# A change to a kernel

A Trainium2 kernel in Tile. Each change is traced through the code before it is run; then its result is given, and at the end why.

## The inputs

From the reference program:

~~~python
D_MODEL = 2048
BATCH = 1
SEQ = 512
DEPTH = 1
GRID_W = 64
CTX_LEN = 256
D_HGRN = 1024
HGRN_HEADS = 8
HGRN_HEAD_DIM = D_HGRN // HGRN_HEADS
CHUNK = 64
D_POOL = 512
POOL_WINDOWS = (2, 4, 8, 16)
POOL_GROUP = D_POOL // len(POOL_WINDOWS)
D_CONV = 512
D_FF = 5632
D_IN = 5 * D_HGRN + D_POOL + 3 * D_CONV
ALPHA = (2 * DEPTH) ** 0.25
BETA = (8 * DEPTH) ** -0.25
EPS = 1e-6
F_MIN = 1e-30
F32 = jnp.float32
kernel_name = 'hybrid_hgrn2_pool_shortconv_dit'
_first_inputs = setup_inputs
_narrow_inputs = setup_inputs
_drawn_inputs = setup_inputs
def setup_inputs(seed: int = 0):
    key = jax.random.key(seed)
    ks = iter(jax.random.split(key, 24))
    def nrm(shape, s):
        return s * jax.random.normal(next(ks), shape, F32)
    D = D_MODEL
    return {
        'x': nrm((BATCH, SEQ, D), 1.0),
        'c': nrm((BATCH, D), 1.0),
        'ctx': nrm((BATCH, CTX_LEN, D), 1.0),
        'c_ctx': nrm((D,), 1.0),
        'w_ada': nrm((DEPTH, D, 6 * D), 0.5 * D ** -0.5),
        'b_ada': nrm((DEPTH, 6 * D), 0.01),
        'w_in': nrm((DEPTH, D, D_IN), D ** -0.5),
        'lb_logits': nrm((2, DEPTH, D_HGRN), 0.5),
        'hgrn_norm_w': 1.0 + nrm((DEPTH, D_HGRN), 0.02),
        'pool_w': nrm((DEPTH, len(POOL_WINDOWS), POOL_GROUP, POOL_GROUP), POOL_GROUP ** -0.5),
        'pool_scale': 1.0 + nrm((DEPTH, D_POOL), 0.1),
        'conv_w': nrm((DEPTH, 3, D_CONV), 3 ** -0.5),
        'w_out': nrm((DEPTH, D, D), BETA * D ** -0.5),
        'ln1_g': 1.0 + nrm((DEPTH, D), 0.02),
        'ln1_b': nrm((DEPTH, D), 0.02),
        'w_up': nrm((DEPTH, D, 2 * D_FF), D ** -0.5),
        'ffn_conv_w': nrm((DEPTH, 3, D_FF), 3 ** -0.5),
        'ffn_conv_b': nrm((DEPTH, D_FF), 0.01),
        'w_down': nrm((DEPTH, D_FF, D), BETA * D_FF ** -0.5),
        'ln2_g': 1.0 + nrm((DEPTH, D), 0.02),
        'ln2_b': nrm((DEPTH, D), 0.02),
    }
def setup_inputs(seed=0):
    import zlib
    import numpy as np
    out = dict(_first_inputs(seed))
    spreads = {}
    factors = {'ctx': 29.852,
     'c_ctx': 8.0,
     'b_ada': 8.0,
     'hgrn_norm_w': 167.369,
     'pool_scale': 30.467,
     'ln1_g': 22.132,
     'ln1_b': 21.603,
     'ffn_conv_b': 200.0,
     'ln2_g': 23.742,
     'ln2_b': 24.108,
     'w_up': 3.088,
     'ffn_conv_w': 3.788,
     'w_down': 3.095}
    for name, (base, spread) in spreads.items():
        noise = np.random.default_rng([zlib.crc32(name.encode()), seed]).standard_normal(out[name].shape)
        drawn = base * np.exp(spread * noise) if base else spread * noise
        out[name] = jnp.asarray(drawn.astype(out[name].dtype))
    for name, factor in factors.items():
        out[name] = (out[name] * factor).astype(out[name].dtype)
    return out
def setup_inputs(seed=0):
    out = dict(_narrow_inputs(seed))
    wider = {'hgrn_norm_w': 3.13, 'pool_scale': 3.13, 'conv_w': 6.85, 'ln2_g': 3.21, 'ln2_b': 3.18}
    for name, times in wider.items():
        mean = out[name].mean()
        out[name] = (mean + times * (out[name] - mean)).astype(out[name].dtype)
    return out
def setup_inputs(seed=0):
    import zlib
    import numpy as np
    out = dict(_drawn_inputs(seed))
    spreads = {}
    factors = {}
    for name, (base, spread) in spreads.items():
        noise = np.random.default_rng([zlib.crc32(name.encode()), seed]).standard_normal(out[name].shape)
        drawn = base * np.exp(spread * noise) if base else spread * noise
        out[name] = jnp.asarray(drawn.astype(out[name].dtype))
    for name, factor in factors.items():
        out[name] = (out[name] * factor).astype(out[name].dtype)
    return out
~~~

## The kernel

This version passes the check below. Parts that the changes do not touch are left out, as marked.

~~~python
from contextlib import ExitStack
import numpy as np
import concourse.bass as bass
import concourse.tile as tile
from concourse import mybir
from concourse.masks import make_identity
F32 = mybir.dt.float32
F32R = mybir.dt.float32r
U8 = mybir.dt.uint8
AF = mybir.ActivationFunctionType
ALU = mybir.AluOpType
PSUM = bass.MemoryType.PSUM
P = 128
D = 2048
KT = D // P
L = 512
LC = 256
NTT = L // P
H = 8
DH = 1024
DFF = 5632
NFF = DFF // P
ALPHA = 2.0 ** 0.25
EPS = 1e-6
F_MIN = 1e-30
LEVELS = (1, 2, 4, 8, 16, 32, 64)
POOL_WINDOWS = (2, 4, 8, 16)
ADA_BLOCKS = (1, 1, 2, 4, 4, 4)
K_BLOCKS = (1, 1, 2, 4, 4, 4)
AHEAD = 600
SPLIT_PAIRS = 3
PORTIONS = (14, 14, 12, 4)
def vw(ap, dims, off=0):
    return bass.AP(tensor=ap.tensor, offset=ap.offset + off,
                   ap=[list(ap.ap[0])] + [list(d) for d in dims])
def host_constants():
    i = np.arange(P)
    masks = np.zeros((P, 7, P), np.float32)
    masks[:, 0] = i[:, None] == i[None]
    for n, m in enumerate(LEVELS[1:]):
        masks[:, n + 1] = ((i[:, None] // (2 * m)) == (i[None] // (2 * m))) & (
            (i[:, None] // m) != (i[None] // m))
    sel = np.zeros((P, 8), np.float32)
    for g in range(4):
# ... lines 45 to 49 left out
    t = np.arange(64)
    inv = np.zeros((P, 4, 64), np.float32)
    for g, w in enumerate(POOL_WINDOWS):
        cnt = np.minimum(t + w // 2, 64) - np.maximum(t - w // 2, 0)
        inv[:, g] = (1.0 / cnt.astype(np.float32))[None]
    return {"k_masks": masks, "k_sel": sel, "k_inv": inv}
class Kernel:
    def __init__(self, ctx, tc, I, out):
        self.tc, self.nc, self.I, self.out = tc, tc.nc, I, out
        self.ctx = ctx
        self.persist = ctx.enter_context(tc.tile_pool(name="persist", bufs=1))
        self.ps = ctx.enter_context(tc.tile_pool(name="ps", bufs=1, space=PSUM))
        self.ahead = 0
    def mmbank(self, name, dt=F32):
        return self.ps.tile([P, 512], dt, name=name, tag="mm", bufs=5)
    def glbank(self, name):
        return self.ps.tile([P, 512], F32, name=name, tag="gl", bufs=3)
    def a2(self, name, dt=F32R, n=512):
        return self.persist.tile([P, n], dt, name=name, tag="a2", bufs=34)
    def wload(self, name, src, n, cols, split=True, lo_engine=None):
        nc = self.nc
        with self.tc.high_priority(offset=self.ahead):
            raw = self.persist.tile([P, n, cols], F32, name=f"wr_{name}", tag="wr", bufs=3)
            nc.sync.dma_start(out=raw, in_=src.rearrange("(k p) c -> p k c", p=P))
            if not split:
                return raw
            hi = self.persist.tile([P, n, cols], F32R, name=f"wh_{name}", tag="wh", bufs=2)
            lo = self.persist.tile([P, n, cols], F32R, name=f"wl_{name}", tag="wl", bufs=2)
            nc.scalar.copy(out=hi, in_=raw)
            (lo_engine or nc.vector).tensor_tensor(out=lo, in0=raw, in1=hi.bitcast(F32), op=ALU.subtract)
        return hi, lo
    def mm3(self, out, st, mv, start, stop):
        mm = self.nc.tensor.matmul
        mm(out=out, lhsT=st[0], rhs=mv[0], start=start, stop=False)
        mm(out=out, lhsT=st[0], rhs=mv[1], start=False, stop=False)
        mm(out=out, lhsT=st[1], rhs=mv[0], start=False, stop=stop)
    def rstd(self, pool, var_ap, name, tag, n=1, scale=None):
        nc = self.nc
        t = pool.tile([P, n], F32, name=f"{name}_e", tag=f"{tag}_e", bufs=2)
        if scale is None:
            nc.vector.tensor_scalar(out=t, in0=var_ap, scalar1=EPS, scalar2=None, op0=ALU.add)
        else:
            nc.vector.tensor_scalar(out=t, in0=var_ap, scalar1=scale, scalar2=EPS,
                                    op0=ALU.mult, op1=ALU.add)
        r = pool.tile([P, n], F32, name=f"{name}_r", tag=f"{tag}_r", bufs=2)
        nc.gpsimd.tensor_tensor(out=r, in0=t, in1=self.mhalf[:, 0:n], op=ALU.pow)
        return r
    def affine(self, y, mv, r, g, b):
        nc = self.nc
        nc.vector.scalar_tensor_tensor(out=y, in0=y, scalar=mv[:, 0:1], in1=g, op0=ALU.subtract, op1=ALU.mult)
        nc.vector.scalar_tensor_tensor(out=y, in0=y, scalar=r, in1=b, op0=ALU.mult, op1=ALU.add)
    def setup(self):
        nc, I, pp = self.nc, self.I, self.persist
        self.ident = pp.tile([P, P], F32, name="ident")
        make_identity(nc, self.ident)
        self.ones = pp.tile([P, 32], F32, name="ones")
        nc.vector.memset(self.ones, 1.0)
        self.ones_r = pp.tile([P, P], F32R, name="ones_r")
        nc.scalar.copy(out=self.ones_r, in_=vw(self.ones[:, :], [[0, 4], [1, 32]]))
        self.mhalf = pp.tile([P, 4], F32, name="mhalf")
        nc.vector.memset(self.mhalf, -0.5)
        self.zero = pp.tile([P, 1], F32, name="zero")
        nc.vector.memset(self.zero, 0.0)
        self.cols = {}
    def columns(self, pool, parts, name):
        nc = self.nc
        n = sum(a.shape[0] for _, a in parts)
        rows = pool.tile([n, P], F32, name=f"rows_{name}", tag="rows", bufs=1)
        o = 0
        for _, a in parts:
# ... lines 120 to 123 left out
        col = self.persist.tile([P, n], F32, name=f"col_{name}")
# ... lines 125 to 129 left out
    def setup_columns1(self, pool):
        nc, I, pp = self.nc, self.I, self.persist
# ... lines 132 to 137 left out
        sg = pool.tile([P, 2 * KT], F32, name="sg_c")
        nc.scalar.activation(out=sg, in_=cc, func=AF.Sigmoid)
        self.csil = pp.tile([P, 2 * KT], F32, name="csil")
        nc.vector.tensor_tensor(out=self.csil, in0=cc, in1=sg, op=ALU.mult)
        self.cpad = pool.tile([P, KT, 32], F32, name="cpad")
# ... lines 143 to 145 left out
    def setup_columns2(self, pool):
        nc, I, pp = self.nc, self.I, self.persist
        f = lambda a: a.rearrange("(n p) -> n p", p=P)
        self.sel = pp.tile([P, 8], F32, name="sel")
        nc.sync.dma_start(out=self.sel, in_=I["k_sel"])
        self.columns(pool, [("b_ada", f(I["b_ada"][0])),
                            ("lb", I["lb_logits"].rearrange("a b (n p) -> (a b n) p", p=P)),
                            ("norm_w", f(I["hgrn_norm_w"][0])),
                            ("pool_scale", f(I["pool_scale"][0]))], "a")
    def setup_columns3(self, pool):
        nc, I, pp = self.nc, self.I, self.persist
        f = lambda a: a.rearrange("(n p) -> n p", p=P)
        self.masks = pp.tile([P, 7, P], U8, name="masks")
        mf = pool.tile([P, 7, P], F32, name="masks_f", tag="xn", bufs=2)
# ... lines 160 to 164 left out
        e = pp.tile([P, 2 * H], F32, name="lb_e")
        mx = pool.tile([P, 2 * H], F32, name="lb_mx")
# ... lines 167 to 169 left out
        s = pool.tile([P, 2 * H], F32, name="lb_s")
        nc.vector.tensor_copy(out=s, in_=e)
        nc.vector.reciprocal(out=s, in_=s)
        pr = pool.tile([P, 2 * H], F32, name="lb_p")
        nc.vector.tensor_tensor(out=pr, in0=e, in1=s, op=ALU.mult)
        self.lb = pp.tile([P, 2 * H], F32, name="lb_lo")
        nc.vector.tensor_tensor(out=self.lb, in0=pr, in1=pr, op=ALU.subtract)
        self.oml = pp.tile([P, 2 * H], F32, name="lb_oml")
        nc.vector.tensor_scalar(out=self.oml, in0=self.lb, scalar1=-1.0, scalar2=1.0,
                                op0=ALU.mult, op1=ALU.add)
    def norm_in(self, src, tiles, rp, name):
        nc = self.nc
        for t, chunks in enumerate(tiles):
            st = rp.tile([P, 4, 6], F32, name=f"st_{name}{t}", tag="st", bufs=2)
            for q, xs in enumerate(chunks):
                nc.vector.bn_stats(out=st[:, q], in_=xs)
            mv = rp.tile([P, 2], F32, name=f"mv_{name}{t}", tag="mv", bufs=2)
            nc.vector.bn_aggr(out=mv, in_=st)
            r = self.rstd(rp, mv[:, 1:2], f"ln_{name}{t}", "ln")
            nmr = rp.tile([P, 1], F32, name=f"nmr_{name}{t}", tag="nmr", bufs=2)
# ... lines 190 to 196 left out
    def load_in(self, xp, rp):
        nc = self.nc
        last = xp.tile([P, NTT, 512], F32, name="x_last", tag="s0", bufs=1)
        self.xn = []
        for t in range(NTT):
            chunks = []
            for j in range(4):
                c = self.a2(f"xn_{t}_{j}", F32) if j < 3 else last[:, t]
                nc.sync.dma_start(out=c, in_=self.I["x"][0, t * P:(t + 1) * P, 512 * j:512 * j + 512])
                chunks.append(c)
            self.xn.append(chunks)
    def load_ctx(self, rp):
        nc = self.nc
        self.cn = []
        for t in range(LC // P):
            chunks = []
            for j in range(4):
                c = (self.a2(f"cn_{t}_{j}", F32) if j < 2 else
                     rp.tile([P, 512], F32, name=f"cn_{t}_{j}", tag="hc", bufs=18))
                nc.sync.dma_start(out=c, in_=self.I["ctx"][0, t * P:(t + 1) * P, 512 * j:512 * j + 512])
                chunks.append(c)
            self.cn.append(chunks)
    def ada_first(self, rp, k0, n):
# ... lines 220 to 223 left out
        for q in range(KT // kp):
            pieces = []
            for s in range(2):
                if n == 1:
                    raw = self.a2(f"ada_{k0}_{q}_{s}", F32).rearrange("p (k c) -> p k c", k=kp)
                else:
                    pool, tag = ((self.xp, "k"), (rp, "xn"))[s]
                    raw = pool.tile([P, kp, nf], F32, name=f"ada_{k0}_{q}_{s}", tag=tag, bufs=2)
# ... lines 232 to 240 left out
        sb = rp.tile([P, nf], F32, name=f"adas_{k0}", tag="adas", bufs=1)
# ... lines 242 to 253 left out
    def modulate1(self, xp, rp, k0, n):
        nc = self.nc
        m = lambda k, i: self.mods1[:, 4 * k + i:4 * k + i + 1]
        tmp = xp.tile([P, n, L], F32, name=f"tx_{k0}", tag="v", bufs=2)
# ... lines 258 to 269 left out
        tmp = rp.tile([P, n, LC], F32, name=f"tc_{k0}", tag="tc", bufs=1)
# ... lines 271 to 278 left out
        h = rp.tile([P, n, LC], F32R, name=f"hch_{k0}", tag="hc", bufs=18)
        l = rp.tile([P, n, LC], F32R, name=f"hcl_{k0}", tag="hc", bufs=18)
        nc.scalar.copy(out=h, in_=tmp)
        nc.gpsimd.tensor_tensor(out=l, in0=tmp, in1=h.bitcast(F32), op=ALU.subtract)
        for e in range(n):
            self.hch.append(h[:, e])
            self.hcl.append(l[:, e])
    def proj_T(self, banks, wt, kts, hi, lo, first, last, shared=False):
        wh, wl = wt
        for j, k in enumerate(kts):
            for h in range(2):
                self.mm3(banks[h], (wh[:, j, h * P:(h + 1) * P], wl[:, j, h * P:(h + 1) * P]),
                         (hi[k], lo[k]),
                         start=(first and j == 0 and (h == 0 or not shared)),
                         stop=(last and j == len(kts) - 1 and (h == 1 or not shared)))
    def proj_N(self, banks, wt, kts, hi, lo, ntt, first, last):
        wh, wl = wt
        for j, k in enumerate(kts):
            for t in range(ntt):
                tk = slice(t * P, (t + 1) * P)
                self.mm3(banks[t // 2][:, (t % 2) * 256:(t % 2) * 256 + 256],
                         (hi[k][:, tk], lo[k][:, tk]), (wh[:, j, :], wl[:, j, :]),
                         start=(first and j == 0 and t % 2 == 0),
                         stop=(last and j == len(kts) - 1 and t % 2 == 1))
    def ramp(self, xp, rp):
        nc, w = self.nc, self.I["w_in"][0]
        self.mods1 = rp.tile([P, KT * 4], F32, name="mods1")
# ... lines 306 to 310 left out
        T0 = [xp.tile([P, 2, L], F32, name=f"T_{h}", tag="t", bufs=2) for h in range(2)]
        V0 = xp.tile([P, NTT, 256], F32, name="v_0", tag="v", bufs=2)
        accC = [[rp.tile([P, 512], F32, name=f"accC_{d}_{p}") for p in range(4)] for d in range(2)]
        accV = [rp.tile([P, 512], F32, name=f"accV_{p}") for p in range(4)]
        def put(dst, src, first):
            if first:
                nc.scalar.copy(out=dst, in_=src)
            else:
                nc.vector.tensor_tensor(out=dst, in0=src, in1=dst, op=ALU.add)
# ... lines 320 to 322 left out
        def advance(k_end):
            while ada and ada[0][0] < k_end:
                b = ada.pop(0)
                if b[0] > 0:
                    self.ada_first(rp, *b)
                for k in range(b[0], b[0] + b[1], 2):
                    self.modulate1(xp, rp, k, min(2, b[1]))
# ... lines 330 to 362 left out
        self.S0 = xp.tile([P, 2, H, P], F32, name="S0", tag="s0", bufs=1)
        for p in range(4):
            kc = [None, None]
            for d in range(2):
                z = accC[d][p]
                kp = rp.tile([P, 2, 512], F32, name=f"ckp_{d}_{p}", tag="xn", bufs=2)
# ... lines 369 to 400 left out
    def gate_f(self, s, col):
        nc = self.nc
        nc.vector.tensor_scalar(out=s, in0=s, scalar1=self.oml[:, col:col + 1], scalar2=self.lb[:, col:col + 1],
                                op0=ALU.mult, op1=ALU.add)
        nc.vector.tensor_scalar(out=s, in0=s, scalar1=F_MIN, scalar2=None, op0=ALU.max)
    def gate_k(self, s, col):
        self.nc.scalar.activation(out=s, in_=s, func=AF.Copy, scale=self.oml[:, col:col + 1])
    def gates(self, zsrc, T, K, d, col):
        nc = self.nc
        nc.scalar.activation(out=K[:, d], in_=zsrc, func=AF.Sigmoid, scale=-1.0)
        nc.scalar.activation(out=T[:, 1 - d], in_=zsrc, func=AF.Sigmoid)
        self.gate_f(T[:, 1 - d], col)
        self.gate_k(K[:, d], col)
    def proj_x(self, name, c0, natural=False):
        w = self.I["w_in"][0]
        b = [self.mmbank(f"px_{name}_{i}") for i in range(2)]
        for q in range(4):
            wt = self.wload(f"x_{name}_{q}", w[512 * q:512 * q + 512, c0:c0 + 256], 4, 256)
            self.background()
            kts = list(range(4 * q, 4 * q + 4))
            if natural:
                self.proj_N(b, wt, kts, self.hxh, self.hxl, NTT, q == 0, q == 3)
            else:
                self.proj_T(b, wt, kts, self.hxh, self.hxl, q == 0, q == 3)
        return b
    def heads(self, xp, gp, T0, V0):
        nc = self.nc
        for p in range(4):
            qs, Qs, gs = [], [], []
            b = self.proj_x(f"q{p}", 256 * p)
            for h in range(2):
                sg = gp.tile([P, L], F32, name=f"sq_{p}_{h}", tag="sig", bufs=1)
                nc.scalar.activation(out=sg, in_=b[h], func=AF.Sigmoid)
                q = gp.tile([P, L], F32, name=f"q_{p}_{h}", tag="q", bufs=2)
                nc.vector.tensor_tensor(out=q, in0=b[h], in1=sg, op=ALU.mult)
                qs.append(q)
            if p == 0:
                T, V = T0, V0
            else:
                V = xp.tile([P, NTT, 256], F32, name=f"v_{p}", tag="v", bufs=2)
                b = self.proj_x(f"v{p}", DH + 256 * p, natural=True)
                for i in range(2):
                    nc.scalar.copy(out=V[:, 2 * i:2 * i + 2].rearrange("p a b -> p (a b)"), in_=b[i])
            b = self.proj_x(f"g{p}", 4 * DH + 256 * p)
            for h in range(2):
                g = gp.tile([P, L], F32, name=f"g_{p}_{h}", tag="gs", bufs=2)
                nc.scalar.activation(out=g, in_=b[h], func=AF.Sigmoid)
                nc.vector.tensor_tensor(out=g, in0=b[h], in1=g, op=ALU.mult)
                gs.append(g)
            if p > 0:
                T = [xp.tile([P, 2, L], F32, name=f"T_{2 * p + h}", tag="t", bufs=2) for h in range(2)]
            K = [xp.tile([P, 2, L], F32, name=f"K_{2 * p + h}", tag="k", bufs=2) for h in range(2)]
            for d in range(2):
                zs = [t[:, 1 - d] for t in T]
                if p > 0:
                    zs = self.proj_x(f"f{d}{p}", DH * (2 + d) + 256 * p)
                for h in range(2):
                    self.gates(zs[h], T[h], K[h], d, d * H + 2 * p + h)
            for h in range(2):
                Q = gp.tile([P, 2, L], F32, name=f"Q_{p}_{h}", tag="Q", bufs=2)
                nc.vector.tensor_tensor(out=Q, in0=vw(qs[h][:, :], [[0, 2], [1, L]]), in1=T[h], op=ALU.mult)
                Qs.append(Q)
            steps = [self.gla(gp, 2 * p + h, qs[h], Qs[h], K[h], T[h], V[:, :, h * P:(h + 1) * P], gs[h])
                     for h in range(2)]
            for _ in zip(*steps):
                pass
            for st in steps:
                for _ in st:
                    pass
    def gla(self, gp, hd, q, Q, K, T, V, gs):
        nc = self.nc
        A = gp.tile([P, L], F32, name=f"A_{hd}", tag="A", bufs=2)
        A3 = A.rearrange("p (c t) -> p c t", c=4)
        Qa, Ka = Q[:, :, :], K[:, :, :]
        T2 = gp.tile([P, 2, L // 2], F32, name=f"T2_{hd}", tag="T2", bufs=2)
        cur, ts_, oth, tso = T[:, :, :], L, T2[:, :, :], L // 2
        n = L
        for li, m in enumerate(LEVELS):
            nb = L // (2 * m)
            kc = gp.tile([P, L], F32, name=f"kc_{hd}_{m}", tag="kc", bufs=2)
            nc.scalar.copy(out=vw(kc[:, :], [[2 * m, nb], [m, 2], [1, m]]),
                           in_=vw(Ka, [[2 * m, nb], [L + m, 2], [1, m]]))
            pl = self.glbank(f"lv_{hd}_{m}")
            for c in range(4):
                nc.tensor.matmul(out=pl[:, c * P:(c + 1) * P], lhsT=kc[:, c * P:(c + 1) * P],
                                 rhs=vw(Qa, [[2 * m, 64 // m], [L + m, 2], [1, m]], c * P), start=True, stop=True)
            if li == 0:
                nc.scalar.copy(out=A, in_=pl)
                kd = gp.tile([P, L], F32, name=f"kd_{hd}", tag="kc", bufs=2)
                nc.gpsimd.tensor_tensor(out=kd, in0=K[:, 0], in1=K[:, 1], op=ALU.add)
                pd = self.glbank(f"dg_{hd}")
                for c in range(4):
                    nc.tensor.matmul(out=pd[:, c * P:(c + 1) * P], lhsT=kd[:, c * P:(c + 1) * P],
                                     rhs=q[:, c * P:(c + 1) * P], start=True, stop=True)
                self.put_masked(A3, pd, 0)
            else:
                self.put_masked(A3, pl, li)
            qv = vw(Qa, [[2 * m, nb], [L + m, 2], [1, m]])
            nc.vector.tensor_tensor(out=qv, in0=qv, in1=vw(cur, [[2, nb], [ts_ - 1, 2], [0, m]], 1), op=ALU.mult)
            kf = vw(Ka, [[2 * m, nb], [1, m]])
            kb = vw(Ka, [[2 * m, nb], [1, m]], L + m)
            nc.gpsimd.tensor_tensor(out=kf, in0=kf, in1=vw(cur, [[2, nb], [0, m]], ts_ + 1), op=ALU.mult)
            nc.gpsimd.tensor_tensor(out=kb, in0=kb, in1=vw(cur, [[2, nb], [0, m]]), op=ALU.mult)
            nc.vector.tensor_tensor(out=vw(oth, [[tso, 2], [1, nb]]), in0=vw(cur, [[ts_, 2], [2, nb]]),
                                    in1=vw(cur, [[ts_, 2], [2, nb]], 1), op=ALU.mult)
            cur, ts_, oth, tso = oth, tso, cur, ts_
            yield
        kT = gp.tile([P, 2, 3, P], F32, name=f"kT_{hd}", tag="kT", bufs=1)
        S = gp.tile([P, 2, 3, P], F32, name=f"S_{hd}", tag="S", bufs=1)
        states = [[None] * 4, [None] * 4]
        for d in range(2):
            pk = self.glbank(f"kTp_{hd}_{d}")
            for i in range(3):
                nc.tensor.transpose(out=pk[:, i * P:(i + 1) * P], in_=K[:, d, (i + d) * P:(i + d + 1) * P],
                                    identity=self.ident)
            nc.scalar.copy(out=kT[:, d].rearrange("p a b -> p (a b)"), in_=pk[:, 0:3 * P])
            pu = self.glbank(f"U_{hd}_{d}")
            for i in range(3):
                nc.tensor.matmul(out=pu[:, i * P:(i + 1) * P], lhsT=kT[:, d, i], rhs=V[:, i + d], start=True, stop=True)
            order = (0, 1, 2) if d == 0 else (2, 1, 0)
            prev = self.S0[:, d, hd]
            states[d][0 if d == 0 else 3] = prev
            for i in order:
                c = i + d
                nc.vector.scalar_tensor_tensor(out=S[:, d, i], in0=prev, scalar=vw(cur, [[1, 1]], (1 - d) * ts_ + c),
                                               in1=pu[:, i * P:(i + 1) * P], op0=ALU.mult, op1=ALU.add)
                prev = S[:, d, i]
                states[d][c + 1 if d == 0 else c - 1] = prev
        po = self.glbank(f"o_{hd}")
        for c in range(4):
            tk = slice(c * P, (c + 1) * P)
            nc.tensor.matmul(out=po[:, tk], lhsT=A[:, tk], rhs=V[:, c], start=True, stop=False)
            nc.tensor.matmul(out=po[:, tk], lhsT=Q[:, 1, tk], rhs=states[0][c], start=False, stop=False)
            nc.tensor.matmul(out=po[:, tk], lhsT=Q[:, 0, tk], rhs=states[1][c], start=False, stop=True)
        ss = gp.tile([P, 4], F32, name=f"ss_{hd}", tag="ss", bufs=2)
        sq = gp.tile([P, P], F32, name=f"sqr_{hd}", tag="sqr", bufs=1)
        for c in range(4):
            nc.scalar.activation(out=sq, in_=po[:, c * P:(c + 1) * P], func=AF.Square, accum_out=ss[:, c:c + 1])
        r = self.rstd(gp, ss, f"rms_{hd}", "rms", n=4, scale=1.0 / P)
        on = gp.tile([P, L], F32, name=f"on_{hd}", tag="sig", bufs=1)
        for c in range(4):
            nc.vector.tensor_scalar(out=on[:, c * P:(c + 1) * P], in0=po[:, c * P:(c + 1) * P],
                                    scalar1=r[:, c:c + 1], scalar2=None, op0=ALU.mult)
        pt = self.glbank(f"oT_{hd}")
        for c in range(4):
            nc.tensor.transpose(out=pt[:, c * P:(c + 1) * P], in_=on[:, c * P:(c + 1) * P], identity=self.ident)
        o = gp.tile([P, L], F32, name=f"ot_{hd}", tag="o", bufs=16)
        nc.vector.scalar_tensor_tensor(out=o, in0=pt, scalar=self.cols["norm_w"][:, hd:hd + 1], in1=gs,
                                       op0=ALU.mult, op1=ALU.mult)
        self.o[hd] = o
    def put_masked(self, A3, pl, i):
        self.nc.vector.copy_predicated(out=A3, mask=vw(self.masks[:, i], [[0, 4], [1, P]]),
                                       data=pl.rearrange("p (c t) -> p c t", c=4))
    def background(self):
        self.bg_due += 2.8
        while self.bg_due >= 1.0:
            self.bg_due -= 1.0
            next(self.bg, None)
    def ada_rest(self, gp):
        nc, w = self.nc, self.I["w_ada"][0]
        for g in range(16):
            acc = gp.tile([P, 512], F32, name=f"aacc_{g}", tag="aacc", bufs=1)
            c0 = 2 * D + 512 * g
            for k in range(KT):
                raw = gp.tile([P, 512], F32, name=f"a2_{g}_{k}", tag="wa", bufs=2)
                nc.sync.dma_start(out=raw, in_=w[k * P:(k + 1) * P, c0:c0 + 512])
                if k == 0:
                    nc.vector.tensor_scalar(out=acc, in0=raw, scalar1=self.csil[:, 0:1], scalar2=None, op0=ALU.mult)
                else:
                    nc.vector.scalar_tensor_tensor(out=acc, in0=raw, scalar=self.csil[:, k:k + 1], in1=acc,
                                                   op0=ALU.mult, op1=ALU.add)
                if k < KT - 1:
                    yield
            pr = self.glbank(f"a2r_{g}")
            for i in range(4):
                nc.tensor.matmul(out=pr[32 * i:32 * i + 32, 0:P], lhsT=self.ones,
                                 rhs=acc[:, i * P:(i + 1) * P], start=True, stop=True)
            rs = gp.tile([P, P], F32, name=f"a2s_{g}", tag="sqr", bufs=1)
            nc.scalar.copy(out=rs, in_=pr[:, 0:P])
            pc = self.glbank(f"a2c_{g}")
            nc.tensor.matmul(out=pc[:, 0:4], lhsT=rs, rhs=self.sel[:, 4:8], start=True, stop=True)
            dst = self.mods2[:, 4 * g:4 * g + 4]
            bc = self.cols["b_ada"][:, 2 * KT + 4 * g:2 * KT + 4 * g + 4]
            if g // 4 == 2:
                nc.vector.scalar_tensor_tensor(out=dst, in0=pc[:, 0:4], scalar=1.0, in1=bc, op0=ALU.add, op1=ALU.add)
            else:
                nc.vector.tensor_tensor(out=dst, in0=pc[:, 0:4], in1=bc, op=ALU.add)
            yield
    def row_prepare(self, name, base, j, dg=None):
        nc = self.nc
        if dg is None:
            dg = self.a2(f"dg_{name}_{j}", F32)
        dh, dl = self.a2(f"dh_{name}_{j}"), self.a2(f"dl_{name}_{j}")
        for i in range(4):
            nc.vector.tensor_scalar(out=dg[:, i * P:(i + 1) * P], in0=self.ident,
                                    scalar1=self.mods2[:, base + 4 * j + i:base + 4 * j + i + 1], scalar2=None,
                                    op0=ALU.mult)
        nc.scalar.copy(out=dh, in_=dg)
        nc.vector.tensor_tensor(out=dl, in0=dg, in1=dh.bitcast(F32), op=ALU.subtract)
        return dh, dl
    def row_chunk(self, pool, name, j, parts, tag):
        nc = self.nc
        pb = self.glbank(f"row_{name}_{j}")
        nc.tensor.matmul(out=pb, lhsT=self.ones_r, rhs=parts[0], start=True, stop=False)
        nc.tensor.matmul(out=pb, lhsT=self.ones_r, rhs=parts[1], start=False, stop=True)
        t = pool.tile([P, 512], F32, name=f"rowt_{name}_{j}", tag=tag[0], bufs=tag[1])
        nc.scalar.copy(out=t, in_=pb)
        return t
    def local(self, gp):
        nc, I = self.nc, self.I
        pw = gp.tile([P, 4, P], F32, name="pool_w", tag="q", bufs=2)
        nc.sync.dma_start(out=pw, in_=I["pool_w"][0].rearrange("g p q -> p g q"))
        inv = gp.tile([P, 4, 64], F32, name="inv", tag="sig", bufs=1)
        nc.sync.dma_start(out=inv, in_=I["k_inv"])
        R = L // 64
        for p in range(2):
            b = self.proj_x(f"pool{p}", 5 * DH + 256 * p)
            for i in range(2):
                g = 2 * p + i
                win = POOL_WINDOWS[g]
                W = 64 + win
                pad = gp.tile([P, R, W], F32, name=f"pad_{g}", tag="Q", bufs=2)
                nc.gpsimd.memset(pad, 0.0)
                nc.vector.tensor_copy(out=pad[:, :, win // 2:win // 2 + 64],
                                      in_=b[i].rearrange("p (r t) -> p r t", t=64))
                src, s = pad, 1
                tmp = gp.tile([P, R, W], F32, name=f"win_{g}", tag="Q", bufs=2)
                sums = tmp
                wlen = W
                while s < win:
                    wlen -= s
                    nc.vector.tensor_tensor(out=sums[:, :, 0:wlen], in0=src[:, :, 0:wlen], in1=src[:, :, s:s + wlen],
                                            op=ALU.add)
                    src = sums
                    s *= 2
                dd = gp.tile([P, R, 64], F32, name=f"pd_{g}", tag="gs", bufs=2)
                nc.vector.tensor_tensor(out=dd, in0=sums[:, :, 0:64], in1=vw(inv[:, g], [[0, R], [1, 64]]), op=ALU.mult)
                nc.vector.tensor_tensor(out=dd, in0=dd, in1=pad[:, :, win // 2:win // 2 + 64], op=ALU.subtract)
                py = self.glbank(f"py_{g}")
                nc.tensor.matmul(out=py, lhsT=pw[:, g], rhs=dd.rearrange("p r t -> p (r t)"), start=True, stop=True)
                o = gp.tile([P, L], F32, name=f"op_{g}", tag="o", bufs=16)
                nc.scalar.activation(out=o, in_=py, func=AF.Copy, scale=self.cols["pool_scale"][:, g:g + 1])
                self.o[H + g] = o
        cw = self.cols["conv_w"]
        base = 5 * DH + 512
        for p in range(2):
            b = self.proj_x(f"cg{p}", base + 512 + 256 * p)
            cg = []
            for i in range(2):
                t = gp.tile([P, L], F32, name=f"cg_{p}_{i}", tag="A", bufs=2)
# ... lines 651 to 654 left out
            for i in range(2):
                n = 2 * p + i
                nc.vector.tensor_tensor(out=cg[i], in0=b[i], in1=cg[i], op=ALU.mult)
                y = gp.tile([P, L], F32, name=f"cy_{p}_{i}", tag="o", bufs=16)
                nc.scalar.activation(out=y, in_=cg[i], func=AF.Copy, scale=cw[:, 4 + n:5 + n])
                c3 = cg[i].rearrange("p (r t) -> p r t", t=64)
                y3 = y.rearrange("p (r t) -> p r t", t=64)
                nc.vector.scalar_tensor_tensor(out=y3[:, :, 1:64], in0=c3[:, :, 0:63], scalar=cw[:, n:n + 1],
                                               in1=y3[:, :, 1:64], op0=ALU.mult, op1=ALU.add)
                nc.vector.scalar_tensor_tensor(out=y3[:, :, 0:63], in0=c3[:, :, 1:64], scalar=cw[:, 8 + n:9 + n],
                                               in1=y3[:, :, 0:63], op0=ALU.mult, op1=ALU.add)
                ys.append(y)
            b = self.proj_x(f"cb{p}", base + 256 * p)
# ... lines 668 to 670 left out
    def split_o(self):
        nc = self.nc
        self.oh, self.ol = [], []
        for k in range(KT):
            h, l = self.a2(f"oh_{k}"), self.a2(f"ol_{k}")
            nc.scalar.copy(out=h, in_=self.o[k])
            nc.vector.tensor_tensor(out=l, in0=self.o[k], in1=h.bitcast(F32), op=ALU.subtract)
            self.oh.append(h)
            self.ol.append(l)
    def out_half(self, cp, hf):
# ... lines 681 to 684 left out
        for t in tts:
            self.y[t] = cp.tile([P, 4, 512], F32, name=f"y_{t}", tag="y", bufs=4)
            nc.sync.dma_start(out=self.y[t], in_=x[t * P:(t + 1) * P].rearrange("p (c j) -> p c j", j=512))
            stats[t] = cp.tile([P, 4, 6], F32, name=f"st1_{t}", tag="st", bufs=4)
        for j in range(4):
            b = [self.mmbank(f"wo_{hf}_{j}_{i}") for i in range(2)]
            for q in range(8):
                if q == 4:
                    parts = self.row_prepare(f"g1_{hf}", 0, j,
                                             cp.tile([P, 512], F32, name=f"dg_{hf}_{j}", tag="rc", bufs=2))
# ... lines 695 to 702 left out
            for i, t in enumerate(tts):
                tmp = cp.tile([P, 512], F32, name=f"wt_{hf}_{j}_{i}", tag="rc", bufs=2)
# ... lines 705 to 709 left out
    def norm_mid(self, cp, hf, stats):
        nc, I = self.nc, self.I
        tts = (2 * hf, 2 * hf + 1)
        mvs, st2 = {}, {}
        for t in tts:
            mv = cp.tile([P, 2], F32, name=f"mv1_{t}", tag="mv", bufs=4)
            nc.vector.bn_aggr(out=mv, in_=stats[t])
            mvs[t] = (mv, self.rstd(cp, mv[:, 1:2], f"ln1_{t}", "ln"))
            st2[t] = cp.tile([P, 4, 6], F32, name=f"st2_{t}", tag="st", bufs=4)
        for j in range(4):
            rows = []
            for nm in ("ln1_g", "ln1_b"):
                rt = cp.tile([P, 512], F32, name=f"{nm}_{hf}_{j}", tag="ra", bufs=2)
# ... lines 723 to 730 left out
        for t in tts:
            mv = cp.tile([P, 2], F32, name=f"mv2_{t}", tag="mv", bufs=4)
            nc.vector.bn_aggr(out=mv, in_=st2[t])
            mvs[t] = (mv, self.rstd(cp, mv[:, 1:2], f"ln2_{t}", "ln"))
        for j in range(4):
            xns = []
            for t in tts:
                mv, r = mvs[t]
                xn = cp.tile([P, 512], F32, name=f"xn2_{t}_{j}", tag="rc", bufs=2)
# ... lines 740 to 742 left out
            for kk in range(2):
# ... lines 744 to 748 left out
                k2 = 2 * j + kk
                tmp = self.a2(f"m2_{hf}_{k2}", F32)
                for e in range(2):
                    k = 2 * k2 + e
                    nc.scalar.activation(out=tmp[:, e * 256:(e + 1) * 256], in_=pt[:, e * 256:(e + 1) * 256],
                                         func=AF.Identity, scale=self.mods2[:, 2 * KT + k:2 * KT + k + 1],
                                         bias=self.mods2[:, KT + k:KT + k + 1])
                if hf == 0:
                    self.h2h.append(cp.tile([P, 2, L], F32R, name=f"h2h_{k2}", tag="hx2", bufs=16))
                    self.h2l.append(cp.tile([P, 2, L], F32R, name=f"h2l_{k2}", tag="hx2", bufs=16))
                tk = slice(hf * 256, hf * 256 + 256)
                t3 = tmp.rearrange("p (e t) -> p e t", e=2)
                hh = self.h2h[k2][:, :, tk]
                nc.scalar.copy(out=hh, in_=t3)
                nc.vector.tensor_tensor(out=self.h2l[k2][:, :, tk], in0=t3, in1=hh.bitcast(F32), op=ALU.subtract)
    def up(self, p, t0, n):
        nc, w = self.nc, self.I["w_up"][0]
        tags = ("mm", "mm", "mm", "gl") if self.upc % 2 == 0 else ("mm", "mm", "gl", "gl")
        self.upc += 1
        nb = {"mm": 5, "gl": 3}
        banks = [self.ps.tile([P, 512], F32, name=f"up_{p}_{t0}_{i}", tag=tags[i], bufs=nb[tags[i]]) for i in range(4)]
# ... lines 770 to 780 left out
        for i in range(2):
# ... lines 782 to 785 left out
            col = lambda nm: self.cols[nm][:, f:f + 1]
            nc.scalar.activation(out=c, in_=g, func=AF.Identity, scale=col("ffn_w1"), bias=col("ffn_b"))
            g3 = g.rearrange("p (r t) -> p r t", t=64)
            c3 = c.rearrange("p (r t) -> p r t", t=64)
            nc.vector.scalar_tensor_tensor(out=c3[:, :, 1:64], in0=g3[:, :, 0:63], scalar=col("ffn_w0"),
                                           in1=c3[:, :, 1:64], op0=ALU.mult, op1=ALU.add)
            nc.vector.scalar_tensor_tensor(out=c3[:, :, 0:63], in0=g3[:, :, 1:64], scalar=col("ffn_w2"),
                                           in1=c3[:, :, 0:63], op0=ALU.mult, op1=ALU.add)
            nc.scalar.activation(out=s, in_=c, func=AF.Sigmoid)
            nc.gpsimd.tensor_tensor(out=s, in0=c, in1=s, op=ALU.mult)
            nc.vector.tensor_tensor(out=c, in0=u, in1=s, op=ALU.mult)
            if f not in self.h:
                self.h[f] = (self.a2(f"hh_{f}"), self.a2(f"hl_{f}"))
            hh, hl = self.h[f][0][:, tk], self.h[f][1][:, tk]
            nc.scalar.copy(out=hh, in_=c)
            nc.gpsimd.tensor_tensor(out=hl, in0=c, in1=hh.bitcast(F32), op=ALU.subtract)
    def acc_y(self, cp, t, j, bank, first, adder=None):
        nc = self.nc
        tmp = self.a2(f"yt_{t}_{j}", F32)
        nc.vector.tensor_tensor(out=tmp, in0=bank, in1=self.g2[j], op=ALU.mult)
        yc = self.y[t][:, j]
        if first:
            nc.vector.scalar_tensor_tensor(out=yc, in0=yc, scalar=ALPHA, in1=tmp, op0=ALU.mult, op1=ALU.add)
        else:
            (adder or nc.vector).tensor_tensor(out=yc, in0=yc, in1=tmp, op=ALU.add)
    def down(self, cp, f0, n, first):
        w = self.I["w_down"][0]
        for j in range(4):
            tags = ("mm", "mm", "mm", "gl") if self.upc % 2 == 0 else ("mm", "mm", "gl", "gl")
            self.upc += 1
            nb = {"mm": 5, "gl": 3}
            banks = [self.ps.tile([P, 512], F32, name=f"dn_{f0}_{j}_{i}", tag=tags[i], bufs=nb[tags[i]]) for i in range(4)]
            for q in range(n // 2):
                r0 = (f0 + 2 * q) * P
                wt = self.wload(f"dn_{f0}_{j}_{q}", w[r0:r0 + 256, 512 * j:512 * j + 512], 2, 512)
                for jj in range(2):
                    f = f0 + 2 * q + jj
                    for t in range(NTT):
                        tk = slice(t * P, (t + 1) * P)
                        self.mm3(banks[t], (self.h[f][0][:, tk], self.h[f][1][:, tk]), (wt[0][:, jj], wt[1][:, jj]),
                                 start=(f == f0), stop=(f == f0 + n - 1))
            for t in range(NTT):
                self.acc_y(cp, t, j, banks[t], first)
    def resident(self, cp, f0, n):
        nc, w = self.nc, self.I["w_down"][0]
        self.res = {}
        for f in range(f0, f0 + n):
            for j2 in range(2):
                raw = self.wload(f"rs_{f}_{j2}", w[f * P:(f + 1) * P, 1024 * j2:1024 * j2 + 1024], 1, 1024, split=False)
                for e in range(2):
                    j = 2 * j2 + e
                    t = cp.tile([P, 2, 512], F32R, name=f"res_{f}_{j}", tag="hx2", bufs=16)
# ... lines 838 to 841 left out
    def finish(self, cp, f0, n):
        nc, I = self.nc, self.I
# ... lines 844 to 850 left out
        for t in range(NTT):
            tk = slice(t * P, (t + 1) * P)
            st = cp.tile([P, 4, 6], F32, name=f"st3_{t}", tag="st", bufs=4)
            for j in range(4):
                bank = self.mmbank(f"fin_{t}_{j}")
                for f in range(f0, f0 + n):
                    r = self.res[f, j]
                    self.mm3(bank, (self.h[f][0][:, tk], self.h[f][1][:, tk]), (r[:, 0], r[:, 1]),
                             start=(f == f0), stop=(f == f0 + n - 1))
                self.acc_y(cp, t, j, bank, False, nc.gpsimd if j < 2 and t < NTT - 1 else None)
                nc.vector.bn_stats(out=st[:, j], in_=self.y[t][:, j])
            mv = cp.tile([P, 2], F32, name=f"mv3_{t}", tag="mv", bufs=4)
            nc.vector.bn_aggr(out=mv, in_=st)
            r = self.rstd(cp, mv[:, 1:2], f"ln3_{t}", "ln")
            nmr = cp.tile([P, 1], F32, name=f"nmr_{t}", tag="nmr", bufs=2)
            nc.vector.tensor_scalar(out=nmr, in0=mv[:, 0:1], scalar1=r, scalar2=-1.0, op0=ALU.mult, op1=ALU.mult)
            pooled = (3, 2) if t < NTT - 1 else (3,)
            for j in (3, 0, 2, 1):
                yc = self.y[t][:, j]
                if j in pooled:
                    nc.scalar.activation(out=yc, in_=yc, func=AF.Identity, scale=r, bias=nmr)
                    nc.gpsimd.tensor_tensor(out=yc, in0=yc, in1=rows["ln2_g", j], op=ALU.mult)
                    nc.gpsimd.tensor_tensor(out=yc, in0=yc, in1=rows["ln2_b", j], op=ALU.add)
                else:
                    self.affine(yc, mv, r, rows["ln2_g", j], rows["ln2_b", j])
                nc.sync.dma_start(out=self.out[0, t * P:(t + 1) * P, 512 * j:512 * j + 512], in_=yc)
    def run(self):
        tc, nc = self.tc, self.nc
        self.setup()
        self.mods2 = self.persist.tile([P, 4 * KT], F32, name="mods2")
        self.o = [None] * KT
        with tc.tile_pool(name="xp", bufs=1) as xp:
            self.xp = xp
            with tc.tile_pool(name="rp", bufs=1) as rp:
                self.setup_columns1(rp)
                self.load_in(xp, rp)
                self.setup_columns2(rp)
                T0, V0 = self.ramp(xp, rp)
            with tc.tile_pool(name="gp", bufs=1) as gp:
                self.bg, self.bg_due = self.ada_rest(gp), 0.0
                self.heads(xp, gp, T0, V0)
                self.local(gp)
                for _ in self.bg:
                    pass
                self.split_o()
        with tc.tile_pool(name="cp", bufs=1) as cp:
# ... lines 897 to 914 left out
            for i, (f0, n) in enumerate(bounds[:-1]):
                end = bounds[-1][0] + bounds[-1][1] if i == len(bounds) - 2 else f0 + n
                while 2 * pair < end:
                    parts = self.row_prepare("g2", 3 * KT, len(self.g2)) if len(self.g2) < 4 else None
                    self.up(pair, 0, L)
                    if parts:
                        j = len(self.g2)
                        self.g2.append(self.row_chunk(cp, "g2", j, parts, g2tags[j]))
                    pair += 1
# ... lines 924 to 926 left out
_INS = ['x', 'c', 'ctx', 'c_ctx', 'w_ada', 'b_ada', 'w_in', 'lb_logits', 'hgrn_norm_w', 'pool_w',
        'pool_scale', 'conv_w', 'w_out', 'ln1_g', 'ln1_b', 'w_up', 'ffn_conv_w', 'ffn_conv_b',
        'w_down', 'ln2_g', 'ln2_b']
def build(tc, aps, out):
    with ExitStack() as ctx:
        Kernel(ctx, tc, aps, out).run()
def kernel(**inputs):
    import concourse.bacc as bacc
    from concourse.bass_utils import run_bass_kernel_spmd
    nc = bacc.Bacc("TRN2", target_bir_lowering=False, num_devices=1)
    arrays, aps = {}, {}
    host = {n: np.ascontiguousarray(inputs[n]) for n in _INS}
    host.update(host_constants())
    for name, a in host.items():
        arrays[f"in_{name}_dram"] = a
        aps[name] = nc.dram_tensor(f"in_{name}_dram", a.shape, mybir.dt.from_np(a.dtype), kind="ExternalInput").ap()
    out = nc.dram_tensor("out_0_dram", (1, L, D), F32, kind="ExternalOutput").ap()
# ... lines 944 to 948 left out
~~~

## The check

Each version is built for the chip and then run in the instruction-level simulator with its race detector on. The run must end, and the outputs must be finite and agree with the reference within bounds. A version can fail by a data race, a semaphore race, a deadlock, NaN or inf, wrong values, a read of memory that it has not written, or a refusal by the build. The simulator fills memory that was never written with NaN and refuses most reads of bytes that still belong to an earlier tile. Tile gives a tile its slot at its first write; tiles of one tag take their slots in the order in which the code first writes them, while other ready work may be reordered; a deadlock over slots is found when the kernel is built. The race detector takes semaphore waits and drains, with what follows from them, as order. Queue order serves between TensorE's matmuls and transposes, except in the row-tile case below; on another engine it does not order a compute instruction's write after an earlier compute instruction's read, whatever the distance. It also counts as data races, when nothing orders them, two engines on one PSUM bank and 32-partition quadrant, reads included; two matmuls from different row tiles of one tiling mode into one bank and quadrant; and two Pool instructions in which different Q7 cores both read or both write the same 16 partitions, the cores being counted from each operand's start partition. A wait on an engine's compute instruction covers its earlier compute instructions. Most reads of SBUF or PSUM bytes last written under another tensor's name are refused, padding included.

## Change 1, to the kernel above

~~~diff
--- before.py
+++ after.py
@@ -28,6 +28,7 @@
 ADA_BLOCKS = (1, 1, 2, 4, 4, 4)
 K_BLOCKS = (1, 1, 2, 4, 4, 4)
 AHEAD = 600
+TAIL_LAG = 4
 SPLIT_PAIRS = 3
 PORTIONS = (14, 14, 12, 4)
 def vw(ap, dims, off=0):
@@ -462,11 +463,10 @@
                 Qs.append(Q)
             steps = [self.gla(gp, 2 * p + h, qs[h], Qs[h], K[h], T[h], V[:, :, h * P:(h + 1) * P], gs[h])
                      for h in range(2)]
-            for _ in zip(*steps):
-                pass
-            for st in steps:
-                for _ in st:
-                    pass
+            for _ in range(len(LEVELS)):
+                for st in steps:
+                    next(st)
+            self.tails, self.bg_calls = steps, 0
     def gla(self, gp, hd, q, Q, K, T, V, gs):
         nc = self.nc
         A = gp.tile([P, L], F32, name=f"A_{hd}", tag="A", bufs=2)
@@ -514,6 +514,7 @@
                 nc.tensor.transpose(out=pk[:, i * P:(i + 1) * P], in_=K[:, d, (i + d) * P:(i + d + 1) * P],
                                     identity=self.ident)
             nc.scalar.copy(out=kT[:, d].rearrange("p a b -> p (a b)"), in_=pk[:, 0:3 * P])
+            yield
             pu = self.glbank(f"U_{hd}_{d}")
             for i in range(3):
                 nc.tensor.matmul(out=pu[:, i * P:(i + 1) * P], lhsT=kT[:, d, i], rhs=V[:, i + d], start=True, stop=True)
@@ -526,6 +527,7 @@
                                                in1=pu[:, i * P:(i + 1) * P], op0=ALU.mult, op1=ALU.add)
                 prev = S[:, d, i]
                 states[d][c + 1 if d == 0 else c - 1] = prev
+        yield
         po = self.glbank(f"o_{hd}")
         for c in range(4):
             tk = slice(c * P, (c + 1) * P)
@@ -533,14 +535,15 @@
             nc.tensor.matmul(out=po[:, tk], lhsT=Q[:, 1, tk], rhs=states[0][c], start=False, stop=False)
             nc.tensor.matmul(out=po[:, tk], lhsT=Q[:, 0, tk], rhs=states[1][c], start=False, stop=True)
         ss = gp.tile([P, 4], F32, name=f"ss_{hd}", tag="ss", bufs=2)
-        sq = gp.tile([P, P], F32, name=f"sqr_{hd}", tag="sqr", bufs=1)
+        on = gp.tile([P, L], F32, name=f"on_{hd}", tag="sig", bufs=1)
         for c in range(4):
-            nc.scalar.activation(out=sq, in_=po[:, c * P:(c + 1) * P], func=AF.Square, accum_out=ss[:, c:c + 1])
+            nc.scalar.activation(out=on[:, c * P:(c + 1) * P], in_=po[:, c * P:(c + 1) * P], func=AF.Square,
+                                 accum_out=ss[:, c:c + 1])
         r = self.rstd(gp, ss, f"rms_{hd}", "rms", n=4, scale=1.0 / P)
-        on = gp.tile([P, L], F32, name=f"on_{hd}", tag="sig", bufs=1)
         for c in range(4):
             nc.vector.tensor_scalar(out=on[:, c * P:(c + 1) * P], in0=po[:, c * P:(c + 1) * P],
                                     scalar1=r[:, c:c + 1], scalar2=None, op0=ALU.mult)
+        yield
         pt = self.glbank(f"oT_{hd}")
         for c in range(4):
             nc.tensor.transpose(out=pt[:, c * P:(c + 1) * P], in_=on[:, c * P:(c + 1) * P], identity=self.ident)
@@ -552,7 +555,12 @@
         self.nc.vector.copy_predicated(out=A3, mask=vw(self.masks[:, i], [[0, 4], [1, P]]),
                                        data=pl.rearrange("p (c t) -> p c t", c=4))
     def background(self):
-        self.bg_due += 2.8
+        if self.tails:
+            next(self.tails[0], None)
+            if self.bg_calls >= TAIL_LAG:
+                next(self.tails[1], None)
+            self.bg_calls += 1
+        self.bg_due += 3.2
         while self.bg_due >= 1.0:
             self.bg_due -= 1.0
             next(self.bg, None)
@@ -571,12 +579,14 @@
                                                    op0=ALU.mult, op1=ALU.add)
                 if k < KT - 1:
                     yield
+            yield
             pr = self.glbank(f"a2r_{g}")
             for i in range(4):
                 nc.tensor.matmul(out=pr[32 * i:32 * i + 32, 0:P], lhsT=self.ones,
                                  rhs=acc[:, i * P:(i + 1) * P], start=True, stop=True)
             rs = gp.tile([P, P], F32, name=f"a2s_{g}", tag="sqr", bufs=1)
             nc.scalar.copy(out=rs, in_=pr[:, 0:P])
+            yield
             pc = self.glbank(f"a2c_{g}")
             nc.tensor.matmul(out=pc[:, 0:4], lhsT=rs, rhs=self.sel[:, 4:8], start=True, stop=True)
             dst = self.mods2[:, 4 * g:4 * g + 4]
@@ -799,7 +809,7 @@
             hh, hl = self.h[f][0][:, tk], self.h[f][1][:, tk]
             nc.scalar.copy(out=hh, in_=c)
             nc.gpsimd.tensor_tensor(out=hl, in0=c, in1=hh.bitcast(F32), op=ALU.subtract)
-    def acc_y(self, cp, t, j, bank, first, adder=None):
+    def acc_y(self, cp, t, j, bank, first):
         nc = self.nc
         tmp = self.a2(f"yt_{t}_{j}", F32)
         nc.vector.tensor_tensor(out=tmp, in0=bank, in1=self.g2[j], op=ALU.mult)
@@ -807,7 +817,7 @@
         if first:
             nc.vector.scalar_tensor_tensor(out=yc, in0=yc, scalar=ALPHA, in1=tmp, op0=ALU.mult, op1=ALU.add)
         else:
-            (adder or nc.vector).tensor_tensor(out=yc, in0=yc, in1=tmp, op=ALU.add)
+            nc.vector.tensor_tensor(out=yc, in0=yc, in1=tmp, op=ALU.add)
     def down(self, cp, f0, n, first):
         w = self.I["w_down"][0]
         for j in range(4):
@@ -857,14 +867,14 @@
                     r = self.res[f, j]
                     self.mm3(bank, (self.h[f][0][:, tk], self.h[f][1][:, tk]), (r[:, 0], r[:, 1]),
                              start=(f == f0), stop=(f == f0 + n - 1))
-                self.acc_y(cp, t, j, bank, False, nc.gpsimd if j < 2 and t < NTT - 1 else None)
+                self.acc_y(cp, t, j, bank, False)
                 nc.vector.bn_stats(out=st[:, j], in_=self.y[t][:, j])
             mv = cp.tile([P, 2], F32, name=f"mv3_{t}", tag="mv", bufs=4)
             nc.vector.bn_aggr(out=mv, in_=st)
             r = self.rstd(cp, mv[:, 1:2], f"ln3_{t}", "ln")
             nmr = cp.tile([P, 1], F32, name=f"nmr_{t}", tag="nmr", bufs=2)
             nc.vector.tensor_scalar(out=nmr, in0=mv[:, 0:1], scalar1=r, scalar2=-1.0, op0=ALU.mult, op1=ALU.mult)
-            pooled = (3, 2) if t < NTT - 1 else (3,)
+            pooled = (3, 2, 1) if t < NTT - 1 else (3,)
             for j in (3, 0, 2, 1):
                 yc = self.y[t][:, j]
                 if j in pooled:
@@ -887,7 +897,7 @@
                 self.setup_columns2(rp)
                 T0, V0 = self.ramp(xp, rp)
             with tc.tile_pool(name="gp", bufs=1) as gp:
-                self.bg, self.bg_due = self.ada_rest(gp), 0.0
+                self.bg, self.bg_due, self.tails = self.ada_rest(gp), 0.0, []
                 self.heads(xp, gp, T0, V0)
                 self.local(gp)
                 for _ in self.bg:
~~~

### Trace

**Step 1. The hunks in order.**
- `TAIL_LAG = 4` is a new integer.
- `heads`: seven `next` calls per head replace the drain, and both generators are kept in `self.tails`. This affects the order of the tail's tiles.
- `gla`: three new yields follow the first copy of `kT` in each `d`, the state loop, and `on`. The square scratch moves from tag `sqr` to `on` (tag `sig`, bufs=1), 4 x 128 columns.
- `background`: advances `tails[0]`, and `tails[1]` once `bg_calls >= 4`. The rate becomes 3.2.
- `ada_rest`: two new yields, around `pr`/`rs` (tags `gl` and `sqr`).
- `acc_y` and `finish`: the add moves to Vector, and `pooled` gains chunk 1.
- `run`: `self.tails` starts as `[]`.

**Step 2. Where does the generator stand after `heads`?**
`LEVELS` has 7 entries and each ends in `yield`, so seven `next` calls stop both heads at level 64. The remaining stages are:
- s1: `kT` for d=0.
- s2: U and states for d=0, then `kT` for d=1. The yield sits inside the `d` loop.
- s3: U and states for d=1.
- s4: `po`, `ss`, `on`.
- s5: `pt`, `o`.

Each `proj_x` makes four `background()` calls. Calls 0 to 4 run s1 to s5 of the first head. The second head begins at call 4, so its s1 to s5 are calls 4 to 8. The pair therefore needs nine calls, which spans three `proj_x`.

**Step 3. Tags `kT` and `S`, bufs=1.**
The first head reads `S` last in s4 (call 3) and `kT` in s3 (call 2). The second head writes them from call 4. They do not interleave.

**Step 4. Pairs 0 to 2: does the next pair take a tile that a tail still needs?**
- Calls 0-3 are in `q{p+1}`, 4-7 in `v{p+1}`, and 8 is the first of `g{p+1}`.
- `q` (2 slots): the old `q` is read only at level 0, so it is free.
- `V` (2 slots, one tile per pair): the new V takes the other slot.
- `gs`: the old tiles are read in s5, at calls 4 and 8. The new `g` is written after call 11.
- `K`, `Q`, `A`, `T2`: these are rewritten after `g` or `f`, past call 8. After seven swaps `cur` is `T2`, so `T` is not read by the tail.
- `sig` (1 slot): `on` of the first head is written at call 3 and read by the transposes at call 4. `sg` of `q{p+1}` is written between them in code. Its write must wait for those transposes. They need only `on` and a `gl` bank, and the `gl` tiles between `o_` and `oT_` are at most those of `ada_rest`, which need no `sg`. The transposes are ready work and can go ahead, so this place has no cycle.

**Step 5. The last pair: who drains heads 6 and 7?**
After p=3, `heads` returns with `self.tails` holding two generators and `bg_calls` 0. `run` calls `self.local(gp)` directly, and nothing in the printed code drains the tails first. Two runs of `local` are left out, but both lie in its conv part. The pool part and `proj_x` are printed. Calls 0-3 fall in `proj_x("pool0")`, calls 4-7 in `proj_x("pool1")`.

**Step 6. Tag `Q`, bufs=2.**
- The two slots hold `Q_3_0` and `Q_3_1`.
- `Q_3_0` is last read by `rhs=states` matmuls with `lhsT=Q[...]` of `o_6`, at call 3.
- `Q_3_1` is last read by the same lines for `o_7`. That is s4 of the second head, call 7, inside `pool1`.
- Between `pool0` and `pool1` the code writes `pad_0` (tag `Q`) and `win_0` (tag `Q`). `pad_0` may take the slot of `Q_3_0`. It stays live until `in1=pad[:, :, win // 2:win // 2 + 64]`, which comes after the window sums.
- `win_0` therefore needs the slot of `Q_3_1`, and waits for the `o_7` matmuls.

Here the waiting read is later in code, as in step 4. Can it go ahead?

**Step 7. Can `o_7` be written before `win_0`?**
- `o_7` is a `glbank` tile, and tiles of one tag are first written in code order.
- Apart from the tiles of `ada_rest`, the code order in `gl` is: `o_6` at call 3, then `py_0` and `py_1` after `pool0`, then `oT_6`, `kTp_7_0`, `U_7_0`, `kTp_7_1`, `U_7_1`, `o_7` at calls 4-7.
- `py_0` is first written by `nc.tensor.matmul(out=py, lhsT=pw[:, g], rhs=dd...)`. `dd` reads `sums`, and `sums` is `win_0`.

The chain closes: `win_0` waits for the release of `Q_3_1`, which waits for the `o_7` matmuls, which wait by tag order for the first write of `py_0`. That write needs `dd`, and `dd` needs `win_0`. No reordering of ready work breaks it.

**Step 8. Tag `sig`, bufs=1, at the same place.**
`inv` is written at the head of `local` and read last by `dd` of g=3, after `pool1`. `on_6` is first written at call 3, behind `inv` in the tag. `oT_6` needs `on_6`, and `o_7` follows `oT_6` in `gl`. So the release of `inv` needs `dd` of g=3, which needs `win_0`, which needs `o_7`, which needs `on_6`, which needs `inv` released. This is a second cycle through the same wait.

**Step 9. Tag `gs`, bufs=2.**
`pd_0` needs the slot of `g_3_0`, read by `o` of head 6 at call 4. That follows `oT_6`, which is behind `py_0` in `gl`, and `py_0` needs `pd_0`. This is a third cycle.

**Step 10. The remaining hunks.**
- In `on`, the square result is overwritten by `tensor_scalar` after `rstd` has consumed `ss`. The write follows a dependency through `ss`, and Tile tracks the overlap.
- `ada_rest` now has 18 yields per group. `rs` spans one yield and no other `sqr` user remains, and `for _ in self.bg` still drains the rest.
- In `finish`, the Pool operands are SBUF tiles (`yc`, `rows`). The `rows` lines are left out, but chunk 1 was already read through `rows["ln2_g", 1]` by `affine`. `scale=r, bias=nmr` gives (y-mean)·r, the same value as `affine`.

**Step 11. Weighing.**
The last two hunks look harmless, and the moved tails hold for pairs 0 to 2. After pair 3 the tails run into the pool branch, where three slot cycles close, in `Q` with `gl`, in `sig`, and in `gs`. Each holds on every schedule because it rests on tag order and data dependence alone. Slots are assigned while the kernel is built, before any value is computed, so a slot deadlock reported by the build is the forecast.

Verdict before the run: it deadlocks (chance of passing: 4 in 100).

### Result

The version deadlocked.

~~~text
DeadlockException: Deadlock detected!
Tile oh_1_9134 (needed by I-9136, InstTensorCopy from kernel.py::686) is waiting for a slot of tag 'a2' of pool 'persist' (bufs=34); all of that tag's slots are held by hxh_0_334, hxh_10_1504, hxh_11_1514, hxh_12_2103, hxh_13_2113, hxh_14_2136, hxh_15_2146, hxh_1_409, hxh_2_720, hxh_3_730, hxh_4_1031, hxh_5_1041, hxh_6_1064, hxh_7_1074, hxh_8_1471, hxh_9_1481, hxl_0_335, hxl_10_1505, hxl_11_1515, hxl_12_2104, hxl_13_2114, hxl_14_2137, hxl_15_2147, hxl_1_410, hxl_2_721, hxl_3_731, hxl_4_1032, hxl_5_1042, hxl_6_1065, hxl_7_1075, hxl_8_1472, hxl_9_1482, oh_0_9130, ol_0_9131.
Tile on_6_7884 (needed by I-7885, InstActivation from kernel.py::540) is waiting for a slot of tag 'sig' of pool 'gp' (bufs=1); all of that tag's slots are held by inv_7714.
Tile win_0_7933 (needed by I-7934, InstTensorTensor from kernel.py::642) is waiting for a slot of tag 'Q' of pool 'gp' (bufs=2); all of that tag's slots are held by Q_3_1_7522, pad_0_7930.
Tile a2_13_2_8079 (needed by I-8080, InstDMACopy from kernel.py::574) is waiting for a slot of tag 'wa' of pool 'gp' (bufs=2); all of that tag's slots are held by a2_13_0_8036, a2_13_1_8039.
Tile aacc_13_8035 (needed by I-8038, InstTensorScalarPtr from kernel.py::576) is waiting for a slot of tag 'aacc' of pool 'gp' (bufs=1); all of that tag's slots are held by aacc_12_7482.
Tile px_ch0_1_8388 (needed by I-8407, InstMatmult from kernel.py::84) is waiting for a slot of tag 'mm' of pool 'ps' (bufs=5); all of that tag's slots are held by px_cg0_1_8211, px_ch0_0_8387, px_pool0_1_7717, px_pool1_0_7955, px_pool1_1_7956.
Tile wh_x_ch0_2_8469 (needed by I-8471, InstTensorCopy from kernel.py::79) is waiting for a slot of tag 'wh' of pool 'persist' (bufs=2); all of that tag's slots are held by wh_x_ch0_0_8391, wh_x_ch0_1_8430.
Tile cg_0_1_8385 (needed by I-8386, InstTensorCopy from kernel.py::661) is waiting for a slot of tag 'A' of pool 'gp' (bufs=2); all of that tag's slots are held by A_7_7546, cg_0_0_8383.
[cut]
~~~

## Trying a fix

Steps 5 to 8 found it: `win_0` waits behind `Q_3_1` and `pad_0`, and `on_6` behind `inv`, since the last pair's tails run inside `local`. A repair must finish both tails before `local`; draining in `run` keeps pairs 0 to 2 overlapped.

~~~diff
--- before.py
+++ after.py
@@ -900,4 +900,7 @@
                 self.bg, self.bg_due, self.tails = self.ada_rest(gp), 0.0, []
                 self.heads(xp, gp, T0, V0)
+                for st in self.tails:
+                    for _ in st:
+                        pass
                 self.local(gp)
                 for _ in self.bg:
~~~

Heads 6 and 7 now write `on`, `po` and `pt` before `inv`, `pad_0` and `py_0`, so all three cycles open. Draining one head after the other suits `kT` and `S` with one slot each, and `background` then meets exhausted generators, which return None. The 100 background calls still cover the 288 yields of `ada_rest`. What remains is a fault hidden in the earlier pairs or in `finish`; the message names no slot of pairs 0 to 2, so passing is likely. Chance of passing: 91 in 100.

The patched version passed the check.

The run confirms the build ends and the outputs agree once heads 6 and 7 finish before `local`; the patched version was not run on a chip. It cures the fault and adds no order beyond finishing the last pair. Finishing the tails first is one repair, not the only one as "must" says: the three circles would also open if `on`, `pad`, `win` and `pd` had slots of their own, which was not run. In code order the last pair's tails are no longer interleaved with `pool0`, `pool1` and the first background call of `cg0`. The count of 100 calls includes the ch projections, whose lines are left out. No hunk ran alone.

## Why change 1 failed

The deciding rule is the check's: a tile gets its slot at its first write, and tiles of one tag are first written in code order. A wait for a slot therefore closes into a circle when the releasing read is queued, by its own tag, behind the waiting work.

Before the change, the `zip` loop and the drain after it in `heads` finished every pair, in code order, before the first tile of `local`.

On a chip. The build stops while the instructions are being ordered, so no program exists and nothing reaches a chip.

The trace in hindsight. Step 5 decided it by asking who drains heads 6 and 7; steps 6 to 9 built the circles. One slip: step 4 says "the old `q` is read only at level 0", but `in0=vw(qs[h][:, :], [[0, 2], [1, L]])` in `heads` reads it too, before the tail, so the conclusion stands. Step 10 slips as well where it calls (y-mean)·r "the same value as `affine`": `affine` also multiplies by g and adds b, so the two paths agree only after the two Pool operations that follow, and up to rounding. The `gs` circle of step 9 is absent from the printed part of the message; the drain removes it in the patched version as well. The patched version still defers the tails of pairs 0 to 2, which bears out what step 4 says of `sig`.

To carry over. When a generator's remaining stages are deferred into later work, check at the end of the loop who drains the last ones, and list each tag they share with the code that follows. A later-coded release of a slot needed earlier deadlocks if its own tiles queue behind the waiting work.
